# A change to a kernel

A Trainium2 kernel in raw Bass. Each change is traced through the code before it is run; then its result is given, and at the end why.

## The inputs

From the reference program:

~~~python
D_MODEL = 1024
BATCH = 1
SEQ = 512
DEPTH = 2
CHUNK = 64
HEAD_DIM = 64
NORM_EPS = 1e-6
D_FF = 2816
A_HEADS = 4
A_LEFT_CHUNKS = 8
A_REL_PAST = 128
A_REL_SIZE = CHUNK + A_REL_PAST
B_HEADS = 4
B_CONV = 4
C_Q_HEADS = 8
C_KV_HEADS = 2
C_WINDOW = 128
C_WINDOW_CHUNKS = C_WINDOW // CHUNK
ROPE_THETA = 10000.0
N_BRANCH = 3
N_ADA = 9
A_W = A_HEADS * HEAD_DIM
B_W = B_HEADS * HEAD_DIM
C_QW = C_Q_HEADS * HEAD_DIM
C_KVW = C_KV_HEADS * HEAD_DIM
IN_SIZES = (A_W, A_W, A_W, 3 * B_W, B_W, B_HEADS, B_HEADS, C_QW, C_KVW, C_KVW, N_BRANCH * D_MODEL)
IN_TOTAL = 3 * A_W + 4 * B_W + 2 * B_HEADS + C_QW + 2 * C_KVW + N_BRANCH * D_MODEL
F32 = jnp.float32
kernel_name = 'hybrid_chunk_causal_encoder_block'
_drawn_inputs = setup_inputs
def setup_inputs(seed: int = 0) -> dict:
    key = jax.random.key(seed)
    ks = jax.random.split(key, 24)
    def nrm(k, shape, scale):
        return jax.random.normal(k, shape, jnp.float32) * scale
    def gain(k, shape):
        return 1.0 + 0.05 * jax.random.normal(k, shape, jnp.float32)
    dt = jnp.exp(jax.random.uniform(ks[12], (DEPTH, B_HEADS), jnp.float32, math.log(1e-3), math.log(1e-1)))
    return {
        'x': nrm(ks[0], (BATCH, SEQ, D_MODEL), 1.0),
        'c': nrm(ks[1], (BATCH, D_MODEL), 1.0),
        'ada_w': nrm(ks[2], (DEPTH, D_MODEL, N_ADA * D_MODEL), 0.5 * D_MODEL ** -0.5),
        'ada_b': nrm(ks[3], (DEPTH, N_ADA * D_MODEL), 0.1),
        'ffn1_norm_g': gain(ks[4], (DEPTH, D_MODEL)),
        'ffn1_w_in': nrm(ks[5], (DEPTH, D_MODEL, 2 * D_FF), D_MODEL ** -0.5),
        'ffn1_w_out': nrm(ks[6], (DEPTH, D_FF, D_MODEL), D_FF ** -0.5),
        'mix_norm_g': gain(ks[7], (DEPTH, D_MODEL)),
        'mix_w_in': nrm(ks[8], (DEPTH, D_MODEL, IN_TOTAL), D_MODEL ** -0.5),
        'a_rel_bias': nrm(ks[9], (DEPTH, A_HEADS, A_REL_SIZE), 0.5),
        'b_conv_w': nrm(ks[10], (DEPTH, B_CONV, 3 * B_W), B_CONV ** -0.5),
        'b_a_log': jnp.log(jax.random.uniform(ks[11], (DEPTH, B_HEADS), jnp.float32, 1.0, 16.0)),
        'b_dt_bias': dt + jnp.log(-jnp.expm1(-dt)),
        'b_norm_g': gain(ks[13], (DEPTH, HEAD_DIM)),
        'c_sinks': nrm(ks[14], (DEPTH, C_Q_HEADS), 1.0),
        'w_up_a': nrm(ks[15], (DEPTH, A_W, D_MODEL), A_W ** -0.5),
        'w_up_b': nrm(ks[16], (DEPTH, B_W, D_MODEL), B_W ** -0.5),
        'w_up_c': nrm(ks[17], (DEPTH, C_QW, D_MODEL), C_QW ** -0.5),
        'mix_w_out': nrm(ks[18], (DEPTH, D_MODEL, D_MODEL), D_MODEL ** -0.5),
        'ffn2_norm_g': gain(ks[19], (DEPTH, D_MODEL)),
        'ffn2_w_in': nrm(ks[20], (DEPTH, D_MODEL, 2 * D_FF), D_MODEL ** -0.5),
        'ffn2_w_out': nrm(ks[21], (DEPTH, D_FF, D_MODEL), D_FF ** -0.5),
        'final_norm_g': gain(ks[22], (D_MODEL,)),
    }
def setup_inputs(seed=0):
    import zlib
    import numpy as np
    out = dict(_drawn_inputs(seed))
    spreads = {}
    factors = {'ffn1_norm_g': 5.019,
     'mix_norm_g': 3.318,
     'a_rel_bias': 3.478,
     'b_norm_g': 6.765,
     'c_sinks': 46.651,
     'ffn2_norm_g': 5.062}
    for name, (base, spread) in spreads.items():
        noise = np.random.default_rng([zlib.crc32(name.encode()), seed]).standard_normal(out[name].shape)
        drawn = base * np.exp(spread * noise) if base else spread * noise
        out[name] = jnp.asarray(drawn.astype(out[name].dtype))
    for name, factor in factors.items():
        out[name] = (out[name] * factor).astype(out[name].dtype)
    return out
~~~

## The kernel

This version passes the check below. Parts that the changes do not touch are left out, as marked.

~~~python
from contextlib import ExitStack
import numpy as np
import concourse.bass as bass
from concourse import mybir
F32 = mybir.dt.float32
F32R = mybir.dt.float32r
ALU = mybir.AluOpType
ACT = mybir.ActivationFunctionType
AX = mybir.AxisListType
P = 128
D_MODEL, SEQ, DEPTH = 1024, 512, 2
CHUNK, HEAD = 64, 64
D_FF = 2816
EPS = 1e-6
KD = D_MODEL // P
# ... lines 16 to 18 left out
KMAX = max(F_HALF)
ADA_FIRST, ADA_LAYER, ADA_MAIN = 16, 72, 56
ADA_LOTS = KD
RAW = 4
UNITS = 180
LAG = 3
SUB = 60
MIX = SUB
# ... lines 27 to 42 left out
    def __init__(self, sem, per_layer, credit=0):
        self.sem, self.per_layer, self.credit = sem, per_layer, credit
    def at(self, layer, n):
        return layer * self.per_layer + (n + self.credit)
def encoder_kernel(nc, a, out):
    ctx = ExitStack()
    with ctx:
        base = [16512]
        def place(name, shape, dt, at=None):
            size = 4 * int(np.prod(shape[1:]))
            size = (size + 31) // 32 * 32
            off = base[0] if at is None else at
            if at is None:
                base[0] += size
            return nc.alloc_sbuf_tensor_at(name, shape, dt, offset=off)
        A0 = base[0]
        base[0] += 65536
        x = place("x", [P, KD, SEQ], F32)
        uh = place("uh", [P, KD, SEQ], F32R)
        ul = place("ul", [P, KD, SEQ], F32R)
        RAW0 = base[0]
        raw = place("raw", [P, RAW, KMAX * P], F32)
        WH0 = base[0]
        wh = place("wh", [P, 2, KMAX * P], F32R)
        wl = place("wl", [P, 2, KMAX * P], F32R)
# ... lines 68 to 77 left out
        ident = place("ident", [P, P], F32)
# ... lines 79 to 87 left out
        cos = place("cos", [P, SEQ], F32)
        sin = place("sin", [P, SEQ], F32)
# ... lines 90 to 103 left out
        ab_T = place("ab_T", [8, SEQ], F32)
        warm = place("warm", [P, 2], F32)
        gate_hold = place("gate_hold", [P, SEQ], F32)
        ssq = place("ssq", [P, SEQ], F32)
        sq = place("sq", [P, 2, SEQ], F32)
        h32 = place("h32", [P, 2, SEQ], F32, A0 + 57344)
        silu_s = place("silu_s", [P, 2, SEQ], F32, A0 + 61440)
        hh = place("hh", [P, KMAX, SEQ], F32R, A0)
        hl = place("hl", [P, KMAX, SEQ], F32R, A0 + KMAX * 2048)
        t_buf = place("t_buf", [P, 4, SEQ], F32, A0 + 49152)
        ada0 = place("ada0", [P, 16, KD * P], F32, A0)
        oh = place("oh", [P, KD, SEQ], F32R, A0)
        ol = place("ol", [P, KD, SEQ], F32R, A0 + 16384)
        W0 = A0 + 32768
        bp = place("bp", [P, 8, SEQ], F32, W0)
# ... lines 119 to 121 left out
        wT = place("wT", [P, 2, SEQ], F32, A0)
# ... lines 123 to 127 left out
        Ym = place("Ym", [P, 8, CHUNK], F32, A0 + 30720)
        cT = place("cT", [P, 8, CHUNK], F32, A0 + 20480)
        eg = place("eg", [P, 2, 2, P], F32, A0 + 22528)
        pc = place("pc", [P, 6, SEQ], F32, W0)
# ... lines 132 to 137 stand in the diff
        sco = place("sco", [P, 8, 2 * P], F32, W0 + 16384)
        pT = place("pT", [P, TT, SEQ], F32, W0 + 24576)
        up_m = place("up_m", [P, 5, SEQ], F32, W0 + 12288)
        assert base[0] <= 229368, base[0]
        PS = ctx.enter_context(nc.psum_tensor("PS", [P, 8, SEQ], F32))
        gates_dram = nc.dram_tensor("gates_dram", (24, P, SEQ), F32, kind="Internal").ap()
        def sig(name, per_layer=0, credit=0):
            return Signal(ctx.enter_context(nc.semaphore(name)), per_layer, credit)
        arrived = [sig(f"arrived{j}", 16 * UNITS // RAW) for j in range(RAW)]
# ... lines 147 to 152 stand in the diff
        cond_done = sig("cond_done")
        layer_in = sig("layer_in", 16 * 5)
        x_in = sig("x_in")
        ada0_in = [sig(f"ada0_in{j}") for j in range(ADA_LOTS)]
# ... lines 157 to 168 left out
        uh_done = sig("uh_done", 24)
        ul_done = sig("ul_done", 24)
        silu_done = sig("silu_done", 44, 2)
# ... lines 172 to 177 left out
        in_done = sig("in_done", 44, 4)
# ... lines 179 to 261 left out
        def _(e):
# ... lines 263 to 275 left out
            def load(l, m, j, src, K):
                n = l * UNITS + (4 * m + j + 1)
                e.wait_ge(hi_ready.sem, n)
                e.wait_ge(lo_ready.sem, n)
                e.dma_start(raw[:, j, 0:K * P], src).then_inc(arrived[j].sem, 16)
            for l in range(DEPTH):
                def ffn(first, name):
                    m0 = first // RAW
                    for half, F in enumerate(F_HALF):
# ... lines 285 to 287 left out
                        m0 += F // 2
                        with e.Fori(0, 2) as i:
                            for j in range(4):
                                load(l, m0 + i, j, a[f"{name}_out{half}"][l * 8 + 4 * i + j], F)
# ... lines 292 to 299 left out
                with e.Fori(0, 11) as i:
                    for j in range(4):
                        load(l, MIX // RAW + i, j, a["mix_in"][l * 44 + 4 * i + j], KD)
                with e.Fori(0, 2) as i:
                    for j in range(4):
                        load(l, U_UP // RAW + i, j, a["mix_up"][l * 8 + 4 * i + j], KD)
                with e.Fori(0, 2) as i:
                    for j in range(4):
                        load(l, U_OUT // RAW + i, j, a["mix_out"][l * 8 + 4 * i + j], KD)
                ffn(2 * SUB, "ffn2")
# ... lines 310 to 315 left out
        def _(e):
# ... lines 317 to 323 left out
            for t, src in ((tri, "tri"), (same_chunk, "same_chunk"), (tri_c, "tri_c"), (later_c, "later_c"),
                           (ident_c, "ident_c"), (rot, "rot"), (cos, "cos"),
                           (sin, "sin"), (c_mask, "c_mask"), (a_mask, "a_mask")):
                e.dma_start(t[:, :], a[src]).then_inc(tables_in.sem, 16)
            e.dma_start(level_mask[:, :, :], a["level_mask"]).then_inc(tables_in.sem, 16)
# ... lines 329 to 331 left out
            for l in range(DEPTH):
                with e.Fori(0, ADA_MAIN // 2) as i:
                    for j in range(2):
                        load_unit(l, i, j, l * ADA_LAYER + 2 * i + (ADA_FIRST + j))
                with e.Fori(ADA_MAIN // 2, ADA_LAYER // 2) as i:
# ... lines 337 to 339 left out
        def _(e):
            e.wait_ge(consts_in.sem, 16 * 6)
            def unit(l, n, j, K, bank, xh, xl, waits=None, ks=None):
                ks = range(K) if ks is None else ks
                if ks[0] == 0:
                    e.wait_ge(lo_ready.sem, n + (1 + RAW))
                for k in ks:
                    if waits is not None:
                        waits(k)
                    for w, v in ((wh, xh), (wh, xl), (wl, xh)):
                        mm = e.matmul(PS[:, bank, :], w[:, j % 2, k * P:(k + 1) * P], v[:, k, :],
                                      start=(k == 0 and w is wh and v is xh), stop=(k == K - 1 and w is wl))
                if ks[-1] == K - 1:
                    mm.then_inc(unit_done.sem, 1)
            def first_pair(l, n, banks, s):
                for step in range(KD + LAG):
                    for j, k in ((0, step), (1, step - LAG)):
                        if not 0 <= k < KD:
                            continue
                        if k == 0:
                            e.wait_ge(lo_ready.sem, n + (j + 1 + RAW))
                        if j == 0:
                            e.wait_ge(uh_done.sem, uh_done.at(l, 8 * s + k + 1))
                        for w, v in ((wh, uh), (wl, uh), (wh, ul)):
                            if j == 0 and v is ul:
                                e.wait_ge(ul_done.sem, ul_done.at(l, 8 * s + k + 1))
                            mm = e.matmul(PS[:, banks[j], :], w[:, j, k * P:(k + 1) * P], v[:, k, :],
# ... lines 367 to 372 stand in the diff
                e.wait_ge(ssq_done.sem, ssq_done.at(l, 6 * (s + 1)))
                for t in range(TT):
                    e.matmul(PS[:, 6, t:t + 1], ssq[:, t * P:(t + 1) * P], ones_mean[:, 0:1],
                             start=t == 0, stop=False)
# ... lines 377 to 379 left out
                                  start=False, stop=t == TT - 1)
                mm.then_inc(norm_mm.sem, 1)
                e.wait_ge(rstd_done.sem, rstd_done.at(l, s + 1))
                for t in range(TT):
# ... lines 384 to 389 stand in the diff
                for half, F in enumerate(F_HALF):
                    def in_unit(i, j):
                        n = l * UNITS + 4 * i + (n0 + j)
                        f = l * 44 + 2 * i + (base_f + F_HALF[0] * half + j // 2)
                        e.wait_ge((h_done if j % 2 else silu_done).sem, f + 1)
# ... lines 395 to 402 stand in the diff
                            in_unit(i, j)
                    n0 += 2 * F
                    fs = base_f + (F_HALF[0] if half == 0 else 22)
                    with e.Fori(0, 2) as i:
                        for j in range(4):
                            n = l * UNITS + 4 * i + (n0 + j)
                            e.wait_ge(x_done.sem, l * 40 + 4 * i + (out_index(l, s, half, j) + 1))
                            def h_there(k):
                                if k >= F - 2:
                                    e.wait_ge(hl_done.sem, hl_done.at(l, fs - (F - 1 - k)))
                            unit(l, n, j, F, 4 + j % 2, hh, hl, h_there if j == 0 else None)
                    n0 += 8
            def mixing(l):
                def proj(m):
                    e.wait_ge(in_done.sem, l * 44 + (m + 1))
                    unit(l, l * UNITS + (MIX + m), m, KD, m % 4, uh, ul)
                at_quarter = [0]
                def gates(quarters):
                    for _ in range(quarters):
                        g, part = divmod(at_quarter[0], 4)
                        at_quarter[0] += 1
                        m = gate_unit(g)
                        if part == 0:
                            if g in (18, 23):
                                e.wait_ge(bias_done.sem, bias_done.at(l, TT if g == 18 else 2 * TT))
                            else:
                                e.wait_ge(in_done.sem, in_done.at(l, m if g >= 17 else m - 1))
                        unit(l, l * UNITS + (MIX + m), m, KD, gate_bank(g), uh, ul,
                             ks=range(2 * part, 2 * part + 2))
                def proj_a(i, ks=range(KD)):
                    if ks[0] == 0:
# ... lines 434 to 441 stand in the diff
                    for v, w in ((uh, ab_hi), (ul, ab_hi), (uh, ab_lo)):
                        mm = e.matmul(PS[0:8, 6, :], w[:, k, :], v[:, k, :],
                                      start=(k == 0 and v is uh and w is ab_hi), stop=(k == KD - 1 and w is ab_lo))
                mm.then_inc(ab_mm.sem, 1)
                for i in range(4):
                    proj(9 + i)
                    if i == 0:
                        e.wait_ge(tables_in.sem, 16 * 11)
                        e.wait_ge(ab_copied.sem, ab_copied.at(l, 1))
                        for t in range(TT):
                            mm = e.transpose(PS[:, 6, 8 * t:8 * t + 8], ab_T[:, t * P:(t + 1) * P], ident[0:8, 0:8])
# ... lines 453 to 465 left out
                e.wait_ge(in_done.sem, in_done.at(l, 14))
                e.wait_ge(ab_a.sem, ab_a.at(l, 5))
                e.wait_ge(ab_v.sem, ab_v.at(l, 5))
                halves = (slice(0, 64), slice(64, 128))
# ... lines 470 to 514 left out
                def by_token(t):
                    if t % 2:
                        e.wait_ge(tok_done.sem, tok_done.at(l, t))
                    elif t:
# ... lines 519 to 647 left out
                e.wait_ge(in_done.sem, in_done.at(l, M_A))
                scores_c(0)
                proj_a(0)
                for t in range(TT):
# ... lines 652 to 669 left out
                    for z, kt in enumerate(kts):
# ... lines 671 to 674 left out
                        for h in range(8):
                            mm = e.transpose(PS[:, 4 + h // 4, (h % 4) * P:(h % 4 + 1) * P],
                                             sco[:, h, kt * P:(kt + 1) * P], ident[:, :])
# ... lines 678 to 690 left out
                def scores_a(t):
                    for h in range(4):
                        r = slice(64 * (h % 2), 64 * (h % 2) + 64)
# ... lines 694 to 697 left out
                e.wait_ge(in_done.sem, in_done.at(l, gate_unit(19)))
                scores_a(0)
                for y in range(2):
                    for t in range(TT):
                        mm = e.transpose(PS[:, 4 + y, t * P:(t + 1) * P], pc[:, 4 + y, t * P:(t + 1) * P], ident[:, :])
                mm.then_inc(vt_mm.sem, 1)
                for t in range(TT):
# ... lines 705 to 712 left out
                    for kt in range(t + 1):
                        e.wait_ge(pt_done.sem, pt_done.at(l, n_pt + max(kt - 1, 0)))
                        for h in range(4):
                            sh = sco[:, 2 * h:2 * h + 2, :].rearrange("p a n -> p (a n)")
                            mm = e.transpose(PS[:, 4 + kt % 2, h * P:(h + 1) * P], sh[:, kt * P:(kt + 1) * P], ident[:, :])
# ... lines 718 to 721 left out
                    for two in range(2):
                        for kt in range(t + 1):
                            for h in (2 * two, 2 * two + 1):
                                r = slice(64 * (h % 2), 64 * (h % 2) + 64)
# ... lines 726 to 729 left out
                for d in range(KD):
                    n = l * UNITS + (U_UP + d)
                    e.wait_ge(mg_used.sem, l * 8 + (d + 1))
                    e.wait_ge(lo_ready.sem, n + (1 + RAW))
                    for b, ks in ((2, range(4, 8)), (1, range(2, 4)), (0, range(0, 2))):
                        if d == 0 and b == 0:
                            e.wait_ge(o_lo.sem, o_lo.at(l, 8))
                            e.wait_ge(in_done.sem, in_done.at(l, M_IN))
                        for k in ks:
                            for w, v in ((wh, oh), (wh, ol), (wl, oh)):
                                mm = e.matmul(PS[:, 3 * (d % 2) + b, :], w[:, d % 2, k * P:(k + 1) * P], v[:, k, :],
                                              start=(k == ks[0] and w is wh and v is oh),
                                              stop=(k == ks[-1] and w is wl))
                        mm.then_inc((up_part if b else unit_done).sem, 1)
                with e.Fori(0, 2) as i:
                    for j in range(4):
                        n = l * UNITS + 4 * i + (U_OUT + j)
# ... lines 747 to 749 left out
                        unit(l, n, j, KD, 6 + j % 2, uh, ul, m_there if j == 0 else None)
            for l in range(DEPTH):
                norm(l, 0)
                ffn(l, 0, 0)
                norm(l, 1)
                mixing(l)
# ... lines 756 to 767 stand in the diff
                        split(l, m0 + 1, i, j - 2, K)
# ... lines 769 to 779 stand in the diff
            def split(l, m0, i, j, K):
# ... lines 781 to 802 stand in the diff
                    e.activation(uh[:, k, :], t_buf[:, k % 4, :], ACT.Identity, bias=mod[:, k:k + 1])\
                        .then_inc(uh_done.sem, 1)
            def ffn(l, s, first, last):
                base_f = 22 * (s // 2)
                for half, F in enumerate(F_HALF):
                    f0 = base_f + F_HALF[0] * half
                    def use_in(i, j):
                        multiplied(l, first + j, i)
                        f = l * 44 + 2 * i + (f0 + j // 2)
                        if j % 2 == 0:
                            e.wait_ge(h_done.sem, f + 1)
                            e.activation(silu_s[:, j // 2, :], PS[:, j // 2, :], ACT.Silu).then_inc(silu_done.sem, 1)
                        else:
# ... lines 816 to 822 stand in the diff
                            d = 4 * i + j
                            if d == 1:
# ... lines 825 to 837 stand in the diff
                    e.activation(dst, PS[:, bank, :], ACT.Copy).then_inc(in_done.sem, 1)
                def project_a(i):
                    multiplied(l, MIX + M_A + i)
                    e.activation(pc[:, i, :], PS[:, 7, :], ACT.Copy).then_inc(in_done.sem, 1)
                    ahead(MIX + M_A + i)
                def gate_step(g):
                    m = gate_unit(g)
                    if g < 17:
                        ahead(MIX + m)
                    multiplied(l, MIX + m)
# ... lines 848 to 850 left out
                    e.activation(hold[:, :], PS[:, gate_bank(g), :], ACT.Copy).then_inc(in_done.sem, 1)
                    if g >= 17:
                        ahead(MIX + m)
                    e.wait_ge(in_done.sem, in_done.at(l, m + 1))
# ... lines 855 to 899 left out
                for q in range(PAIRS):
                    for lv in range(LEVELS):
                        g = LEVELS * q + lv
                        if lv >= 1:
                            e.wait_ge(y_mm.sem, y_mm.at(l, g + 1))
                            e.activation(Ym[:, :, :], PS[:, 5, :].rearrange("p (s n) -> p s n", s=8), ACT.Copy)\
                                .then_inc(y_done.sem, 1)
                        if GATE_AT[g] is not None:
# ... lines 908 to 911 left out
                    e.activation(u_val[:, 2 * q:2 * q + 2, :, :].rearrange("p t s n -> p (t s n)"), PS[:, 5, :], ACT.Copy)
                    for c in range(2):
                        by_chunk = wT[:, :, 2 * P * q:2 * P * (q + 1)].rearrange("p a (t c n) -> p c t a n", t=2, c=2)
                        last = e.activation(by_chunk[:, c, :, :, :], PS[:, 6 + c, 0:4 * CHUNK]
                                            .rearrange("p (t a n) -> p t a n", t=2, a=2), ACT.Copy)
                    last.then_inc(uw_done.sem, 1)
# ... lines 918 to 920 left out
                for c in range(2):
                    by_chunk = bp[:, 4:6, :].rearrange("p a n -> p (a n)").rearrange("p (u c n) -> p c u n", c=2, n=CHUNK)
                    last = e.activation(by_chunk[:, c, :, :], PS[:, 6 + c, :].rearrange("p (u n) -> p u n", n=CHUNK), ACT.Copy)
                last.then_inc(o_done.sem, 1)
# ... lines 925 to 934 left out
                def normalised_hi(i):
                    e.wait_ge(on_step.sem, on_step.at(l, 3 * (i + 1)))
                    e.activation(oh[:, 2 + i, :], bp[:, 4 + i, :], ACT.Copy).then_inc(ob_hi.sem, 1)
                def probs_T(n, banks, dst):
                    e.wait_ge(pt_mm.sem, pt_mm.at(l, n + 1))
                    e.activation(dst, banks, ACT.Copy).then_inc(pt_done.sem, 1)
                n = 0
                for t in range(TT):
# ... lines 943 to 962 left out
                    if t == 0:
                        normalised_hi(1)
                        e.wait_ge(vt_mm.sem, vt_mm.at(l, 1))
                        e.activation(v_tok[:, :, 0:P], PS[:, 6, :].rearrange("p (t n) -> p t n", t=TT), ACT.Copy)\
# ... lines 967 to 972 left out
                    e.activation(oh[:, 4:8, t * P:(t + 1) * P], PS[:, 6, :].rearrange("p (a n) -> p a n", a=4),
                                 ACT.Copy).then_inc(o_hi.sem, 1)
# ... lines 975 to 981 left out
                e.activation(v_tok[:, :, :].rearrange("p t (y n) -> p y t n", y=2),
                             PS[:, 4:6, :].rearrange("p y (t n) -> p y t n", t=TT), ACT.Copy).then_inc(vt_done.sem, 1)
                for t in range(TT):
                    w = (t + 1) * P
                    e.wait_ge(negmax_done.sem, negmax_done.at(l, 4 + t + 1))
                    for h in range(4):
                        sh = sco[:, 2 * h:2 * h + 2, :].rearrange("p a n -> p (a n)")
                        last = e.activation(sh[:, 0:w], sh[:, 0:w], ACT.Exp, bias=mx[:, 16 + h:17 + h],
                                            accum_out=mx[:, 32 + h:33 + h])
                    last.then_inc(exp_done.sem, 1)
# ... lines 992 to 1000 left out
                    e.activation(oh[:, 0:2, t * P:(t + 1) * P], PS[:, 6, 0:256].rearrange("p (a n) -> p a n", a=2),
                                 ACT.Copy).then_inc(o_hi.sem, 1)
                def sigmoids(d):
                    e.wait_ge(gate_back[d % 2].sem, gate_back[d % 2].at(l, 48 * (d // 2 + 1)))
                    for b in range(3):
                        last = e.activation(g_in[d % 2][b][:, :], g_in[d % 2][b][:, :], ACT.Sigmoid)
                    last.then_inc(sig_done.sem, 1)
# ... lines 1008 to 1010 left out
                for d in range(KD):
# ... lines 1012 to 1016 left out
                        sigmoids(d + 1)
                    e.wait_ge(merge_step.sem, merge_step.at(l, 2 * (d + 1)))
                    e.activation(uh[:, d, :], up_m[:, 3 + d % 2, :], ACT.Copy).then_inc(mh_done.sem, 1)
# ... lines 1020 to 1025 stand in the diff
                    square(l, 1, d)
            e.wait_ge(cond_in.sem, 16)
            e.activation(cond[:, :], cond[:, :], ACT.Silu).then_inc(cond_done.sem, 1)
            e.sem_inc(hi_ready.sem, RAW)
# ... lines 1030 to 1033 left out
            for l in range(DEPTH):
                norm(l, 0, 0)
                ffn(l, 0, 0, False)
                norm(l, 1, SUB)
                mixing(l)
                norm(l, 2, 2 * SUB)
                ffn(l, 2, 2 * SUB, True)
            root(DEPTH, 0)
        @block.vector
        def _(e):
            TTo, TS, STT = e.tensor_tensor, e.tensor_scalar, e.scalar_tensor_tensor
            def split(l, m0, i, j, K):
# ... lines 1046 to 1051 stand in the diff
                if d == 0 or d == KD - 1:
                    return
                e.wait_ge(sq_done.sem, sq_done.at(l, 8 * (s + 1) + d + 1))
                if d >= 2:
                    e.wait_ge(ssq_done.sem, ssq_done.at(l, 6 * (s + 1) + d - 1))
                TTo(ssq[:, :], ssq[:, :], sq[:, d % 2, :], ALU.add).then_inc(ssq_done.sem, 1)
            def inverse_root(l, s):
                e.wait_ge(root_done.sem, root_done.at(l, s + 1))
                e.reciprocal(rstd_tok[:, :], root_tok[:, :]).then_inc(rstd_done.sem, 1)
            def norm(l, s, n):
                e.wait_ge(ada_step.sem, ada_step.at(l, (0, 32, 56)[s]))
                q, v = bass.ds(l * 3 + s, 1), bass.ds(l * 72 + 24 * s, 16)
                TTo(mod[:, :], ada_sum[:, v], ada_b[:, v], ALU.add).then_inc(mod_done.sem, 1)
                e.wait_ge(mod_done.sem, mod_done.at(l, s + 1))
                STT(out=scale_eff[:, :], in0=mod[:, 8:16], scalar=1.0,
# ... lines 1067 to 1076 stand in the diff
                        e.wait_ge(ul_done.sem, ul_done.at(l, 8 * s + k - 3))
                    STT(out=t_buf[:, k % 4, :], in0=x[:, k, :], scalar=scale_eff[:, k:k + 1], in1=PS[:, 6, :],
                        op0=ALU.mult, op1=ALU.mult).then_inc(t_done.sem, 1)
                scaled(0)
                scaled(1)
                for k in range(KD):
                    e.wait_ge(uh_done.sem, uh_done.at(l, 8 * s + k + 1))
                    STT(out=ul[:, k, :], in0=t_buf[:, k % 4, :], scalar=mod[:, k:k + 1], in1=uh[:, k, :],
                        op0=ALU.add, op1=ALU.subtract).then_inc(ul_done.sem, 1)
# ... lines 1086 to 1103 left out
            def residual(l, s, half, d, bank):
                STT(out=x[:, d, :], in0=PS[:, bank, :], scalar=gate_eff[:, d:d + 1], in1=x[:, d, :],
                    op0=ALU.mult, op1=ALU.add).then_inc(x_done.sem, 1)
            def ffn(l, s, first, last):
                base_f = 22 * (s // 2)
                for half, F in enumerate(F_HALF):
                    f0 = base_f + F_HALF[0] * half
                    def use_in(i, j):
# ... lines 1112 to 1114 left out
                        multiplied(l, first + j, i)
                        e.wait_ge(silu_done.sem, f + 3)
# ... lines 1117 to 1120 left out
                        TTo(hl[:, slot, :].rearrange("p a n -> p (a n)"), h32[:, j // 2, :],
                            hh[:, slot, :].rearrange("p a n -> p (a n)"), ALU.subtract).then_inc(hl_done.sem, 1)
                        if s == 0:
                            for b in range(2):
# ... lines 1125 to 1131 stand in the diff
                    def use_out(i, j):
                        multiplied(l, first + j, i)
                        residual(l, s, half, 4 * i + j, 4 + j % 2)
                        if half == 1:
                            add_square(l, s, 4 * i + j)
                        if s == 0 and (half == 0 or i == 0):
# ... lines 1138 to 1148 stand in the diff
                        .then_inc(ab_v.sem, 1)
                    e.wait_ge(ab_v.sem, ab_v.at(l, 3))
                    STT(out=by_t(0), in0=by_t(192), scalar=-1.0,
                        in1=sc[:, 224:228].unsqueeze(1).broadcast_to([P, TT, 4]), op0=ALU.mult, op1=ALU.mult)\
                        .then_inc(ab_v.sem, 1)
                e.wait_ge(ab_hi_done.sem, ab_hi_done.at(l, 1))
                e.wait_ge(tables_in.sem, 16 * 11)
                TTo(ab_lo[:, :, :], ab_raw[:, :, :], ab_hi[:, :, :], ALU.subtract).then_inc(ab_lo_done.sem, 1)
                by_t = lambda c: sc[:, c:c + 16].rearrange("p (t s) -> p t s", t=TT)
                for m in range(14):
# ... lines 1159 to 1165 left out
                    if m == 13:
# ... lines 1167 to 1170 left out
                        TTo(sc[:, 208:224], sc[:, 144:160], sc[:, 128:144], ALU.subtract).then_inc(ab_v.sem, 1)
                    ahead(MIX + m)
                    if m < 6:
                        e.wait_ge(in_done.sem, in_done.at(l, m + 1))
# ... lines 1175 to 1178 left out
                        for back in (1, 2, 3):
                            e.wait_ge(conv_step.sem, conv_step.at(l, 3 * m + back))
                            STT(out=y[:, back:], in0=v[:, :SEQ - back], scalar=conv_w[:, m, 3 - back:4 - back],
# ... lines 1182 to 1205 left out
                def differences(q):
                    e.wait_ge(gcb_mm.sem, gcb_mm.at(l, q + 1))
                    TTo(lT[q][:, :, :], ps8(4 if q else 5), sc[:, 128 + 8 * q:136 + 8 * q].unsqueeze(2)
                        .broadcast_to([P, 8, CHUNK]), ALU.subtract).then_inc(diff_done.sem, 1)
                def products(q, x2, dst):
                    for par in range(2):
                        last = TTo(dst[:, :, 2 * par:2 * par + 2, :],
                                   PS[:, 2 + par, 256 * x2:256 * x2 + 256].rearrange("p (t a n) -> p t a n", t=2, a=2),
                                   tiles(dcy)[:, :, 2 * par:2 * par + 2, :], ALU.mult)
                    last.then_inc(mask_step.sem, 1)
# ... lines 1216 to 1238 left out
                def rope(i):
                    e.wait_ge(rot_mm.sem, rot_mm.at(l, i + 1))
                    TTo(sq[:, i % 2, :], PS[:, 2 + i // 4, :], sin[:, :], ALU.mult).then_inc(rot_step.sem, 1)
                    TTo(ct[i][:, :], ct[i][:, :], cos[:, :], ALU.mult).then_inc(rot_step.sem, 1)
# ... lines 1243 to 1248 left out
                for q in range(PAIRS):
# ... lines 1250 to 1261 left out
                    TTo(Um[:, :, :], by_s(ident_c[:, :]), cT[:, :, :], ALU.subtract).then_inc(u_done.sem, 1)
                    for lv in range(LEVELS):
                        g = LEVELS * q + lv
                        if lv == 0:
                            e.wait_ge(y_mm.sem, y_mm.at(l, g + 1))
                            TTo(Tm[:, :, :], by_s(ident_c[:, :]), ps8(7), ALU.subtract).then_inc(tm_done.sem, 1)
# ... lines 1268 to 1273 left out
                        if lv >= 1:
                            e.wait_ge(z_mm.sem, z_mm.at(l, 5 * q + lv))
                            if lv < LEVELS - 1:
                                TTo(Tm[:, :, :], Tm[:, :, :], ps8(7), ALU.subtract).then_inc(tm_done.sem, 1)
                            e.wait_ge(u_done.sem, u_done.at(l, g))
                            TTo(Um[:, :, :], Um[:, :, :], ps8(6), ALU.subtract).then_inc(u_done.sem, 1)
# ... lines 1280 to 1294 left out
                for n in range(NCH):
                    t, pb = n // 2, 64 * (n % 2)
                    e.wait_ge(ws_mm.sem, ws_mm.at(l, n + 1))
                    for par in range(2):
                        v = u_val[pb:pb + 64, t, 2 * par:2 * par + 2, :]
                        last = TTo(v, v, PS[pb:pb + 64, 2 + par, 0:2 * HEAD].rearrange("p (a n) -> p a n", a=2),
                                   ALU.subtract)
                    last.then_inc(vnew_done.sem, 1)
# ... lines 1303 to 1305 left out
                    for pair in range(2):
                        last = STT(out=st[:, n + 1, pair, :], in0=st[:, n, pair, :], scalar=egl[:, t, pair, n % 2:n % 2 + 1],
                                   in1=PS[:, 4 + n % 2, pair * HEAD:(pair + 1) * HEAD], op0=ALU.mult, op1=ALU.add)
                    last.then_inc(st_done.sem, 1)
# ... lines 1310 to 1322 left out
                def normalised_lo(i):
                    e.wait_ge(ob_hi.sem, ob_hi.at(l, i + 1))
                    TTo(ol[:, 2 + i, :], bp[:, 4 + i, :], oh[:, 2 + i, :], ALU.subtract).then_inc(ob_lo.sem, 1)
                def scaled_scores_c(t):
# ... lines 1327 to 1339 left out
                    TTo(mx[:, 24:32], small[:, 16:24], mx[:, 8:16], ALU.subtract).then_inc(s_step.sem, 1)
# ... lines 1341 to 1350 left out
                def output_lo_c(t):
                    e.wait_ge(o_hi.sem, o_hi.at(l, t + 1))
                    TTo(ol[:, 4:8, t * P:(t + 1) * P], PS[:, 6, :].rearrange("p (a n) -> p a n", a=4),
                        oh[:, 4:8, t * P:(t + 1) * P], ALU.subtract).then_inc(o_lo.sem, 1)
# ... lines 1355 to 1357 left out
                ahead(MIX + M_A)
# ... lines 1359 to 1361 left out
                for t in range(1, TT):
                    scaled_scores_c(t)
                    ahead(MIX + M_A + 2 * t - 1)
                    output_lo_c(t - 1)
                    probs_c(t)
                    ahead(MIX + (M_A + 2 * t if t < TT - 1 else gate_unit(17)))
                ahead(MIX + gate_unit(18))
# ... lines 1369 to 1391 left out
                def output_lo_a(t):
                    e.wait_ge(o_hi.sem, o_hi.at(l, 4 + t + 1))
                    TTo(ol[:, 0:2, t * P:(t + 1) * P], PS[:, 6, 0:256].rearrange("p (a n) -> p a n", a=2),
                        oh[:, 0:2, t * P:(t + 1) * P], ALU.subtract).then_inc(o_lo.sem, 1)
                for t in range(TT):
                    scaled_scores_a(t)
                    if t:
                        ahead(MIX + gate_unit(18 + t))
                        output_lo_a(t - 1)
                    probs_a(t)
                ahead(MIX + gate_unit(22))
                ahead(MIX + gate_unit(23))
                output_lo_a(TT - 1)
                def merged_lo(d):
                    e.wait_ge(mh_done.sem, mh_done.at(l, d + 1))
                    TTo(ul[:, d, :], up_m[:, 3 + d % 2, :], uh[:, d, :], ALU.subtract).then_inc(ml_done.sem, 1)
                for d in range(KD):
# ... lines 1409 to 1412 left out
                    for b in (2, 1):
                        e.wait_ge(up_part.sem, up_part.at(l, 2 * d + 3 - b))
                        last = TTo(up_m[:, b, :], g_in[d % 2][b][:, :], PS[:, 3 * (d % 2) + b, :], ALU.mult)
                    last.then_inc(mg_part.sem, 1)
# ... lines 1417 to 1426 left out
                    if d >= 1:
                        merged_lo(d - 1)
                merged_lo(KD - 1)
                for d in range(KD):
# ... lines 1431 to 1436 stand in the diff
            for s in (lo_ready, unit_done, silu_done, h_done, x_done, in_done, mg_used):
                e.sem_inc(s.sem, s.credit)
            e.wait_ge(cond_done.sem, 1)
            for lot in range(ADA_LOTS):
# ... lines 1441 to 1445 left out
            for l in range(DEPTH):
                norm(l, 0, 0)
                ffn(l, 0, 0, False)
                norm(l, 1, SUB)
                mixing(l)
                norm(l, 2, 2 * SUB)
                ffn(l, 2, 2 * SUB, True)
            inverse_root(DEPTH, 0)
            e.wait_ge(rstd_mm.sem, 3 * DEPTH + 1)
# ... lines 1455 to 1457 left out
def _units(w, cols):
    L, K, _ = w.shape
    w = w[:, :, cols].reshape(L, K // P, P, len(cols) // P, P)
    return np.ascontiguousarray(w.transpose(0, 3, 2, 1, 4)).reshape(-1, P, K // P * P)
# ... lines 1462 to 1464 left out
def _layout(i):
    f32 = np.float32
    L = DEPTH
    i = {k: np.asarray(v) for k, v in i.items()}
    o = {}
    o["x"] = _cols(i["x"].reshape(SEQ, D_MODEL)).transpose(0, 2, 1)
# ... lines 1471 to 1475 left out
    F = D_FF // P
    pairs = np.stack([np.arange(D_FF).reshape(F, P), D_FF + np.arange(D_FF).reshape(F, P)], 1).reshape(-1)
# ... lines 1478 to 1508 left out
    o["ident"] = np.eye(P, dtype=f32)
# ... lines 1510 to 1525 left out
    o["cos"] = np.tile(np.cos(ang).astype(f32), (4, 1))
# ... lines 1527 to 1544 left out
~~~

## The check

Each version is built for the chip and then run in the instruction-level simulator with its race detector on. The run must end, and the outputs must be finite and agree with the reference within bounds. A version can fail by a data race, a semaphore race, a deadlock, NaN or inf, wrong values, a read of memory that it has not written, or a refusal by the build. The simulator fills memory that was never written with NaN and refuses most reads of bytes that still belong to an earlier tile.

## Change 1, to the kernel above

~~~diff
--- before.py
+++ after.py
@@ -132,6 +132,7 @@
         tails = [RAW0 + j * KMAX * 512 + 4096 for j in range(4)] + [WH0 + j * KMAX * 512 + 4096 for j in range(4)]
         ct = [place(f"ct{j}", [P, SEQ], F32, tails[j]) for j in range(6)]
         g_in = [[place(f"g_in{q}{b}", [P, SEQ], F32, tails[3 * q + b]) for b in range(3)] for q in range(2)]
+        third = [[place(f"third{v}{b}", [P, SEQ], F32R, tails[2 * v + b]) for b in range(2)] for v in range(2)]
         lT = [place("lT0", [P, 8, CHUNK], F32, A0 + 24576), place("lT1", [P, 8, CHUNK], F32, tails[6])]
         dcy = place("dcy", [P, 8, CHUNK], F32, tails[7])
         v_tok = place("v_tok", [P, TT, 2 * P], F32, W0 + 12288)
@@ -147,6 +148,9 @@
         hi_ready = sig("hi_ready", UNITS, RAW)
         lo_ready = sig("lo_ready", UNITS, RAW)
         unit_done = sig("unit_done", UNITS, 2)
+        third_hi = sig("third_hi", 3)
+        third_lo = sig("third_lo", 3)
+        second_hi = sig("second_hi", 3)
         consts_in = sig("consts_in")
         tables_in = sig("tables_in")
         cond_in = sig("cond_in")
@@ -367,6 +371,28 @@
                                           start=(k == 0 and w is wh and v is uh), stop=(k == KD - 1 and v is ul))
                         if k == KD - 1:
                             mm.then_inc(unit_done.sem, 1)
+            def first_rows(l, n, banks, s):
+                for j in range(2):
+                    e.wait_ge(lo_ready.sem, n + (j + 1 + RAW))
+                for k in range(KD):
+                    for v in (uh, ul):
+                        e.wait_ge((uh_done if v is uh else ul_done).sem, (uh_done if v is uh else ul_done).at(l, 8 * s + k + 1))
+                        for j in range(2):
+                            for w in ((wh, wl) if v is uh else (wh,)):
+                                mm = e.matmul(PS[:, banks[j], :], w[:, j, k * P:(k + 1) * P], v[:, k, :],
+                                              start=(k == 0 and w is wh and v is uh), stop=(k == KD - 1 and v is ul))
+                            if k == KD - 1 and v is ul:
+                                mm.then_inc(unit_done.sem, 1)
+            def third_unit(l, s, bank):
+                e.wait_ge(third_lo.sem, third_lo.at(l, s))
+                for k in range(KD):
+                    for v, x in ((0, uh), (0, ul), (1, uh)):
+                        mm = e.matmul(PS[:, bank, :], third[v][k // 4][:, k % 4 * P:(k % 4 + 1) * P], x[:, k, :],
+                                      start=(k == 0 and v == 0 and x is uh), stop=(k == KD - 1 and v == 1))
+                mm.then_inc(unit_done.sem, 1)
+            def keep_busy(count):
+                for _ in range(count):
+                    e.matmul(PS[:, 3, 0:256], ident[:, :], cos[:, 0:256], start=True, stop=True)
             def settle():
                 e.sem_inc(settled.sem, 1)
             def norm(l, s):
@@ -384,6 +410,10 @@
                     mm = e.matmul(PS[:, 6, t * P:(t + 1) * P], rstd_tok[:, t:t + 1].broadcast_to([P, P]), ident[:, :],
                                   start=True, stop=True)
                 mm.then_inc(rstd_mm.sem, 1)
+                if (l, s) == (0, 1):
+                    e.wait_ge(tables_in.sem, 16 * 11)
+                if l < DEPTH and (l, s) != (0, 0):
+                    keep_busy(3)
             def ffn(l, s, first):
                 base_f = 22 * (s // 2)
                 n0 = first
@@ -395,8 +425,13 @@
                         unit(l, n, j, KD, (0, 2, 1, 3)[j], uh, ul)
                     if half == 0:
                         e.wait_ge(h_done.sem, h_done.at(l, base_f - 1))
-                        first_pair(l, l * UNITS + n0, (0, 2), s)
-                        in_unit(0, 2)
+                        if (l, s) == (0, 0):
+                            first_pair(l, l * UNITS + n0, (0, 2), s)
+                            in_unit(0, 2)
+                        else:
+                            first_rows(l, l * UNITS + n0, (0, 2), s)
+                            e.wait_ge(silu_done.sem, silu_done.at(l, base_f))
+                            third_unit(l, s, 1)
                         in_unit(0, 3)
                     with e.Fori(1 - half, F // 2) as i:
                         for j in range(4):
@@ -434,8 +469,10 @@
                         e.wait_ge(in_done.sem, in_done.at(l, M_A + i))
                     unit(l, l * UNITS + (MIX + M_A + i), M_A + i, KD, 7, uh, ul, ks=ks)
                 e.wait_ge(in_done.sem, l * 44 + 2)
-                first_pair(l, l * UNITS + MIX, (0, 1), 1)
-                for m in range(2, 9):
+                first_rows(l, l * UNITS + MIX, (0, 1), 1)
+                e.wait_ge(in_done.sem, in_done.at(l, -1))
+                third_unit(l, 1, 2)
+                for m in range(3, 9):
                     proj(m)
                 e.wait_ge(ab_lo_done.sem, ab_lo_done.at(l, 1))
                 for k in range(KD):
@@ -756,12 +793,14 @@
                 norm(l, 2)
                 ffn(l, 2, 2 * SUB)
             norm(DEPTH, 0)
-        def steps(e, l, first, count, K, nxt, split, use, but_last=False):
+        def steps(e, l, first, count, K, nxt, split, use, but_last=None, third_known=None):
             bodies, m0 = count // 4, first // 4
-            def body(i, last):
+            def body(i, last, known=None):
                 for j in range(4):
-                    if last and but_last and j == 3:
-                        pass
+                    if last and but_last is not None and j == 3:
+                        but_last()
+                    elif known is not None and j == 0:
+                        known()
                     elif j < 2:
                         split(l, m0, i, j + 2, K)
                     elif not last:
@@ -769,11 +808,12 @@
                     elif nxt is not None:
                         split(l, m0 + 1, i, j - 2, nxt)
                     use(i, j)
+            peeled = 1 if third_known is not None or bodies == 2 else 0
+            if peeled:
+                body(0, False, third_known)
             if bodies > 2:
-                with e.Fori(0, bodies - 1) as i:
+                with e.Fori(peeled, bodies - 1) as i:
                     body(i, False)
-            else:
-                body(0, False)
             body(bodies - 1, True)
         @block.scalar
         def _(e):
@@ -781,22 +821,38 @@
                 e.wait_ge(arrived[j].sem, l * (16 * UNITS // RAW) + 16 * i + 16 * (m0 + 1))
                 e.wait_ge(unit_done.sem, l * UNITS + 4 * i + (4 * m0 + j + 1))
                 e.activation(wh[:, j % 2, 0:K * P], raw[:, j, 0:K * P], ACT.Copy).then_inc(hi_ready.sem, 1)
+            def split_third(l, s, n):
+                e.wait_ge(arrived[2].sem, l * (16 * UNITS // RAW) + 16 * (n // 4 + 1))
+                e.wait_ge(lo_ready.sem, l * UNITS + (n + RAW))
+                for b in range(2):
+                    last = e.activation(third[0][b][:, :], raw[:, 2, b * SEQ:(b + 1) * SEQ], ACT.Copy)
+                last.then_inc(third_hi.sem, 1)
+            def third_split(l, s):
+                e.wait_ge(third_hi.sem, third_hi.at(l, s))
+                e.sem_inc(hi_ready.sem, 1)
+            def split_second(l, n, part):
+                if part == 0:
+                    e.wait_ge(arrived[1].sem, l * (16 * UNITS // RAW) + 16 * (n // 4 + 1))
+                    e.wait_ge(unit_done.sem, l * UNITS + (n + 1))
+                e.activation(wh[:, 1, part * SEQ:(part + 1) * SEQ], raw[:, 1, part * SEQ:(part + 1) * SEQ], ACT.Copy)\
+                    .then_inc((hi_ready if part else second_hi).sem, 1)
             def multiplied(l, n, i=0):
                 e.wait_ge(unit_done.sem, l * UNITS + 4 * i + (n + 3))
             def square(l, s, d):
                 if d >= 3:
                     e.wait_ge(ssq_done.sem, ssq_done.at(l, 6 * (s + 1) + d - 2))
                 e.activation(ssq[:, :] if d == 0 else sq[:, d % 2, :], x[:, d, :], ACT.Square).then_inc(sq_done.sem, 1)
-            def splits(l, s, n):
-                if s == 0:
-                    split(l, n // 4, 0, 0, KD)
-                split(l, n // 4, 0, 1, KD)
             def root(l, s):
                 e.wait_ge(norm_mm.sem, norm_mm.at(l, s + 1))
                 e.activation(root_tok[:, :], PS[:, 6, 0:TT], ACT.Sqrt, bias=eps[:, 0:1]).then_inc(root_done.sem, 1)
             def norm(l, s, n):
-                root(l, s)
-                splits(l, s, n)
+                if (l, s) == (0, 0):
+                    root(l, s)
+                    split(l, n // 4, 0, 0, KD)
+                    split(l, n // 4, 0, 1, KD)
+                else:
+                    split_second(l, n, 1)
+                    root(l, s)
                 e.wait_ge(mods_done.sem, mods_done.at(l, s + 1))
                 for k in range(KD):
                     e.wait_ge(t_done.sem, t_done.at(l, 8 * s + k + 1))
@@ -816,7 +872,8 @@
                             e.wait_ge(h_done.sem, f + 3)
                             dst = hh[:, bass.ds(2 * i + j // 2, 1), :].rearrange("p a n -> p (a n)")
                             e.activation(dst, h32[:, j // 2, :], ACT.Copy).then_inc(hh_done.sem, 1)
-                    steps(e, l, first, 2 * F, KD, F, split, use_in)
+                    apart = half == 0 and (l, s) != (0, 0)
+                    steps(e, l, first, 2 * F, KD, F, split, use_in, None, (lambda: third_split(l, s)) if apart else None)
                     first += 2 * F
                     def use_out(i, j):
                         if half == 1:
@@ -825,13 +882,22 @@
                                 e.activation(warm[:, 0:1], eps[:, 0:1], ACT.Sqrt)
                             e.wait_ge(x_done.sem, x_done.at(l, out_index(l, s, half, d) + 1))
                             square(l, s, d)
-                    steps(e, l, first, 8, F, KD if half == 0 or not last else None, split, use_out, half == 1)
+                    def early():
+                        n, (l2, s2) = first + 8, (l, 1) if s == 0 else (l + 1, 0)
+                        if l2 < DEPTH:
+                            split_third(l, s2, n)
+                            split_second(l, n, 0)
+                    steps(e, l, first, 8, F, None if half == 1 and l == DEPTH - 1 and last else KD, split, use_out,
+                          early if half == 1 else None)
                     first += 8
             def mixing(l):
                 e.wait_ge(layer_in.sem, layer_in.at(l, 80))
                 e.activation(ab_hi[:, :, :], ab_raw[:, :, :], ACT.Copy).then_inc(ab_hi_done.sem, 1)
                 def ahead(n):
-                    split(l, (n + 2) // 4, 0, (n + 2) % 4, KD)
+                    if n == MIX:
+                        third_split(l, 1)
+                    else:
+                        split(l, (n + 2) // 4, 0, (n + 2) % 4, KD)
                 def project(m, dst, bank):
                     ahead(MIX + m)
                     multiplied(l, MIX + m)
@@ -1020,6 +1086,9 @@
                 for d in range(KD):
                     if d < KD - 1:
                         ahead(U_OUT + d)
+                    else:
+                        split_third(l, 2, 2 * SUB)
+                        split_second(l, 2 * SUB, 0)
                     if d == 1:
                         e.activation(warm[:, 0:1], eps[:, 0:1], ACT.Sqrt)
                     e.wait_ge(x_done.sem, x_done.at(l, out_index(l, 1, 0, d) + 1))
@@ -1046,6 +1115,23 @@
                 e.wait_ge(hi_ready.sem, l * UNITS + 4 * i + (4 * m0 + j + 1 + RAW))
                 TTo(wl[:, j % 2, 0:K * P], raw[:, j, 0:K * P], wh[:, j % 2, 0:K * P], ALU.subtract)\
                     .then_inc(lo_ready.sem, 1)
+            def split_third(l, s):
+                e.wait_ge(third_hi.sem, third_hi.at(l, s))
+                for b in range(2):
+                    last = TTo(third[1][b][:, :], raw[:, 2, b * SEQ:(b + 1) * SEQ], third[0][b][:, :], ALU.subtract)
+                last.then_inc(third_lo.sem, 1)
+            def third_split(l, s):
+                e.wait_ge(third_lo.sem, third_lo.at(l, s))
+                e.sem_inc(lo_ready.sem, 1)
+            def split_second(l, s, n, part):
+                if part:
+                    e.wait_ge(hi_ready.sem, l * UNITS + (n + 2 + RAW))
+                else:
+                    e.wait_ge(second_hi.sem, second_hi.at(l, s))
+                half = slice(part * SEQ, (part + 1) * SEQ)
+                last = TTo(wl[:, 1, half], raw[:, 1, half], wh[:, 1, half], ALU.subtract)
+                if part:
+                    last.then_inc(lo_ready.sem, 1)
             def multiplied(l, n, i=0):
                 e.wait_ge(unit_done.sem, l * UNITS + 4 * i + (n + 3))
             def add_square(l, s, d):
@@ -1067,10 +1153,14 @@
                     in1=norm_g[:, q, :].rearrange("p a n -> p (a n)"), op0=ALU.add, op1=ALU.mult)\
                     .then_inc(mods_done.sem, 1)
                 e.wait_ge(mods_done.sem, mods_done.at(l, s + 1))
-                inverse_root(l, s)
-                if s == 0:
+                if (l, s) == (0, 0):
+                    inverse_root(l, s)
                     split(l, n // 4, 0, 0, KD)
-                split(l, n // 4, 0, 1, KD)
+                    split(l, n // 4, 0, 1, KD)
+                else:
+                    split_second(l, s, n, 0)
+                    split_second(l, s, n, 1)
+                    inverse_root(l, s)
                 e.wait_ge(rstd_mm.sem, rstd_mm.at(l, s + 1))
                 def scaled(k):
                     if k >= 4:
@@ -1125,7 +1215,8 @@
                                 ada_main(l, 2 * i + (j // 2 + 16 * half), b)
                         elif half == 0:
                             ada_next(l, i + ADA_MAIN // 2, j // 2)
-                    steps(e, l, first, 2 * F, KD, F, split, use_in)
+                    apart = half == 0 and (l, s) != (0, 0)
+                    steps(e, l, first, 2 * F, KD, F, split, use_in, None, (lambda: third_split(l, s)) if apart else None)
                     first += 2 * F
                     if half == 0:
                         gate_mods(l, s)
@@ -1138,11 +1229,19 @@
                             ada_main(l, 2 * i + (j // 2 + 12 + 14 * half), j % 2)
                         elif s == 2 and half == 0 and j % 2:
                             ada_next(l, i + (ADA_MAIN // 2 + 6), j // 2)
-                    steps(e, l, first, 8, F, KD if half == 0 or not last else None, split, use_out, half == 1)
+                    def early():
+                        l2, s2 = (l, 1) if s == 0 else (l + 1, 0)
+                        if l2 < DEPTH:
+                            split_third(l2, s2)
+                    steps(e, l, first, 8, F, None if half == 1 and l == DEPTH - 1 and last else KD, split, use_out,
+                          early if half == 1 else None)
                     first += 8
             def mixing(l):
                 def ahead(n):
-                    split(l, (n + 2) // 4, 0, (n + 2) % 4, KD)
+                    if n == MIX:
+                        third_split(l, 1)
+                    else:
+                        split(l, (n + 2) // 4, 0, (n + 2) % 4, KD)
                 def ab_decay():
                     e.wait_ge(ab_a.sem, ab_a.at(l, 4))
                     STT(out=sc[:, 192:208], in0=sc[:, 64:80], scalar=0.0, in1=sc[:, 112:128], op0=ALU.max, op1=ALU.add)\
@@ -1431,6 +1530,8 @@
                     n = U_OUT + d
                     if d < KD - 1:
                         ahead(n)
+                    else:
+                        split_third(l, 2)
                     multiplied(l, n)
                     residual(l, 1, 0, d, 6 + d % 2)
                     add_square(l, 1, d)
~~~

### Trace

1. The diff, hunk by hunk.
 - `third[v][b]`: four [P, SEQ] F32R tiles at `tails[0..3]`, the ends of raw slots 0 to 3.
 - Three semaphores, 3 per layer: `third_hi`, `third_lo`, `second_hi`.
 - PE: `first_rows` (banks 0,2 or 0,1), `third_unit` (bank 1 or 2), `keep_busy` (bank 3), called from `norm`, `ffn` and `mixing`.
 - `steps`: `but_last` becomes a callable, `third_known` is added, and body 0 may be peeled.
 - ACT: `split_third`, `third_split`, `split_second` (slot 1 of `wh`, by halves), a reordered `norm`, `early` in `ffn`, `ahead` in `mixing`, and the last d of the U_OUT loop.
 - DVE: the matching lo parts.

2. Space of `third`. `hl` starts at `A0 + KMAX * 2048` and `t_buf` at 49152, so KMAX = 12. A raw slot is 6144 bytes and its tail begins at 4096, leaving 2048 bytes = SEQ floats. A load with K = KD covers bytes 0 to 4095 and leaves the tail alone. Nothing is added to `base[0]`.

3. Can the ACT write of `third[0]` (tails 0,1) overwrite a raw weight still to be read? Out units of the second half have K = 10 (24 + 20 = 44 in units over two halves) and reach into the tail. ACT waits `lo_ready >= l * UNITS + (n + RAW)`; with credit 4 that means n units, 0 to n-1, have their low part. Both reads of slots 0 and 1 are then over. `third[1]` (tails 2,3) is written by DVE after its own lo splits, and `third_hi` places it behind the ACT hi splits. The next loads with K > 8 come about 20 units later, behind `hi_ready` counts that require unit n+2 multiplied. Closed.

4. `g_in` and `ct` on the same tails. In `mixing`, `split_third(l, 2, 2 * SUB)` comes at d = 7 of the U_OUT loop. The wait for lo of unit 119 (`ahead(U_OUT + 5)` on DVE) lies after all DVE merges in program order, so the `g_in` readers are done. The first writers of `ct` are in lines left out. The printed `project` writes a destination only after `multiplied`, and for m >= 2 that covers unit 2.

5. Counts of the new semaphores. Section (0,0) does not use them; (0,1) gives 1 = 0*3+1, (0,2) gives 2, (1,0) gives 3, (1,1) gives 4. `third_hi.at(l, s)` agrees each time, and so do `second_hi` and `third_lo`.

6. Order of `hi_ready`: unit n is split in the last U_OUT or out trips (j = 2, or `ahead` at d = 6), unit n+1 by part 1 in `norm`, and unit n+2 by the `sem_inc` in `third_split`. Could that `sem_inc`, a sequencer action, pass part 1's increment? ACT's later `t_done` waits need `rstd_mm`, hence `inverse_root`, which DVE runs after its `hi_ready` wait of n + 2 + RAW. So the increment has landed. On DVE the `lo_ready` increment is similarly old.

7. `steps`: out sections have 2 bodies, so body 0 is peeled and body 1 is last. In sections with 24 units and `third_known`, trips are 0, `Fori(1, 5)`, 5. Section (0,0) keeps `Fori(0, 5)`. No trip is lost.

8. PE banks. `third_unit` in `ffn` waits `silu_done.at(l, base_f)` = l*44 + base_f + 2, equal to the old f + 1 with f = l*44 + base_f + 1. In `mixing`, `in_done.at(l, -1)` = l*44 + 3, as `proj(2)` waited. `keep_busy` writes bank 3, whose earlier readers (the in units, the merge) finished before the residuals that `ssq_done` follows; `ident` and `cos` are covered by the `tables_in` wait. Closed.

9. `split_second` on ACT: does part 0 wait for the previous user of `wh` slot 1? The plain split of unit u waits `unit_done >= l * UNITS + 4*i + (4*m0 + j + 1)` = u + 1. With credit 2 that is u - 1 units, that is 0 to u-2; u-2 is the last unit to have used that half of the double buffer. For u = n + 1 the value is n + 2. `split_second` has `e.wait_ge(unit_done.sem, l * UNITS + (n + 1))`: n - 1 units, 0 to n-2. Unit n-1 is not covered. The scale agrees with `multiplied`, where unit n needs n + 3, so unit n-1 needs n + 2.

10. Which slot does unit n-1 read? Take l = 0, s = 0: the out section ends at unit 59 and n = 60. Unit 59 has j = 3, so `w[:, j % 2, ...]` is slot 1, with k from 0 to 9. Part 0 writes `wh[:, 1, 0:512]`, the k = 0..3 of that slot. The wait asks for 61; units 0 to 58 plus credit 2 give 61. It passes when unit 58 ends, exactly when the PE begins unit 59.

11. Does another wait close the gap? `early()` runs at j == 3 of the last body, before `use(1, 3)`. The last ACT wait before it is `x_done` for d = 6, which proves unit 58 only. `lo_ready >= 64` says that unit 59's low weights were written, a condition that unit 59 itself waits on before starting. `arrived[2]` and `arrived[1]` follow loads gated on splits of units 58 and 57. None follows unit 59. The `x_done` wait for d = 7, which would, comes after part 0. The two copies of `split_third` cost time on ACT but order nothing; engines synchronise only through semaphores, as the Trainium skill's architecture page says.

12. The same at the end of `mixing`: n = 120, `split_second(l, 2 * SUB, 0)` sits before the `x_done` wait for d = 7, and the `x_done` passed is d = 6 (unit 118). Unit 119 (j = 3, slot 1, k = 0..7) may still be reading. DVE's part 0 writes `wl` only in `norm`, after `multiplied` of unit n-1, so `wl` is safe. ACT part 1 is also after `x_done` d = 7.

13. Weighing. No cycle of waits was found, operands are legal, and the new tiles are written before being read. The fault is the ACT write to `wh[:, 1, 0:512]`, unordered against PE's reads for unit n-1, first met at unit 59 and repeated at each section end. The race detector should flag it whether or not timing spoils a value; wrong values would be the later symptom. The forecast is a data race.

Verdict before the run: it fails with a data race (chance of passing: 4 in 100).

### Result

The version failed with a data race.

~~~text
RaceCondition: Single-core race (core 0)
WRITE(wh_53) without proper synchronization with prior op READ(wh_53) which is PE instruction #1568, but this WRITE is only synchronized with PE instructions through #1566.
Prior Instruction I-2262 :  PE Matmult out=[dt.float32@PS_set+2560:[[4096, 128], [1, 512]]] in=[dt.float32r@hl_99_set:[[6144, 128], [1, 512]], dt.float32r@wh_53_set+1536:[[3072, 128], [1, 128]]] start_tensor_calc=False stop_tensor_calc=False tile_size=(128, 128) tile_position=(0, 0) 
Current Instruction I-10339 : ACT Activation wait:S[unit_done]>=61 out=[dt.float32r@wh_53_set+1536:[[3072, 128], [1, 512]]] in=[dt.float32@raw_52_set+1536:[[6144, 128], [1, 512]], 0, 1, 0] func=ActivationFunctionType.Copy  update:S[second_hi]++1
~~~

## Trying a fix

Steps 9 to 11 found this. The message's wait `S[unit_done]>=61` is `split_second` part 0 with l = 0, n = 60. The write to `wh_53_set+1536` is slot 1, still read by PE instruction #1568, with PE ordered only through #1566. The bound must include unit n-1, as step 12's call also needs.

~~~diff
--- before.py
+++ after.py
@@ -834,5 +834,5 @@
                 if part == 0:
                     e.wait_ge(arrived[1].sem, l * (16 * UNITS // RAW) + 16 * (n // 4 + 1))
-                    e.wait_ge(unit_done.sem, l * UNITS + (n + 1))
+                    e.wait_ge(unit_done.sem, l * UNITS + (n + 2))
                 e.activation(wh[:, 1, part * SEQ:(part + 1) * SEQ], raw[:, 1, part * SEQ:(part + 1) * SEQ], ACT.Copy)\
                     .then_inc((hi_ready if part else second_hi).sem, 1)
~~~

With credit 2, a bound of n + 2 counts units 0 to n-1, so the last reader of `wh` slot 1 has ended at every section end. Unit n-1 needs neither `second_hi` nor a later ACT square, and DVE's `early` needs only `third_hi`, raised before this wait, so no cycle appears. The remaining risk is a second fault behind this one, likeliest where `third` shares the tails with `ct`, whose first writers are left out. Chance of passing: 78 in 100.

The patched version passed the check.

The pass confirms that the shared helper's new bound orders part 0 behind slot 1's last reader at both call sites; the patched version was not run on a chip. It is a cure, with the bound that the plain `split` asks for: it gives up only the overlap of the part 0 copy with unit n-1's multiplication. The likely clash of `third` with `ct` was a guess at left-out lines, and the check showed none.

## Why change 1 failed

The rule is the code's own count: a write to slot 1 for unit u has to follow unit u - 2, so with a credit of 2 the wait is u + 1. Before the change, `splits` called the plain `split` for unit n + 1 inside `norm`, and its `4 * m0 + j + 1` asked for n + 2.

A chip can be harmed (not run): the Trainium skill's architecture page says engines run in parallel and synchronize only through semaphores, so ACT can replace weights that the PE has yet to load.

The trace in hindsight. The forecast was right. Steps 9 to 11 decided it, and no other printed wait on ACT before part 0 covers unit n - 1.

Step 13 is too wide with "repeated at each section end": `if l2 < DEPTH` skips the last section, (l, s) = (1, 2), so the early write stands at five section ends of six. Step 3's "about 20 units later" fits the feed-forward sections, where it is 24; after n = 60 the next load with K > 8 is for unit 144.

Step 8 gives a wrong reason for `ident`. The eleven printed loads that raise `tables_in` include `ident_c` and `cos` but not `ident`, and the PE already reads `ident` in the (0, 0) `norm`, before that wait; its cover must lie elsewhere, probably in the `consts_in` wait, whose loads are left out. The conclusion there stands.

Step 11 calls `x_done` for d = 6 the last ACT wait before `early()`. The `square` that follows it waits on `ssq_done` as well, which proves only the adds up to d = 4, so the gap stays open.

Step 4 rests partly on left-out lines for the writers of `ct`. Step 12's second site, n = 120, goes through the same helper, and there the patched version waits for `l * UNITS` + 122. Its pass settles, for the simulator, the doubts about the tails, `sem_inc` order and banks.

To carry over. When a split into a double-buffered weight slot is moved earlier under a new wait, subtract the semaphore's credit from the threshold and check that the units proved include the slot's previous reader, here two units before the one being written, unless another wait already covers it.
